# A change to a kernel

A Trainium2 kernel in Tile for eight cores. Each change is traced through the code before it is run; then its result is given, and at the end why.

## The reference

~~~python
import math
import jax, jax.numpy as jnp
from jax import lax
import numpy as np
D_MODEL = 1024
BATCH = 1
SEQ = 512
DEPTH = 1
DEC_BATCH = 1
DEC_SEQ = 1024
PAST_LEN = 128
HEAD_DIM = 64
N_Q_HEADS = 8
N_KV_HEADS = 2
GROUP = N_Q_HEADS // N_KV_HEADS
ATTN_W = N_Q_HEADS * HEAD_DIM
KV_W = N_KV_HEADS * HEAD_DIM
POOL_WINDOWS = (2, 4, 8, 16)
POOL_CH = 128
POOL_W = POOL_CH * len(POOL_WINDOWS)
MIX_W = ATTN_W + POOL_W
IN_W = ATTN_W + 2 * KV_W + POOL_W
D_FF = 4 * D_MODEL
PLE_DIM = 256
GRID_W = 64
ROPE_THETA = 10000.0
ROPE_PAIRS = HEAD_DIM // 4
Q_BLOCK = 128
EPS = 1e-6
kernel_name = "hybrid_gqa_pool_encoder"
def _rmsnorm(x, g):
    xf = x.astype(jnp.float32)
    y = xf * lax.rsqrt(jnp.mean(xf * xf, axis=-1, keepdims=True) + EPS)
    return (y * g.astype(jnp.float32)).astype(x.dtype)
def _grid_angles(T):
    rows = T // GRID_W
    row = jnp.repeat(jnp.arange(rows, dtype=jnp.float32), GRID_W)
    col = jnp.tile(jnp.arange(GRID_W, dtype=jnp.float32), rows)
    inv_freq = ROPE_THETA ** (-jnp.arange(ROPE_PAIRS, dtype=jnp.float32) / ROPE_PAIRS)
    return row[:, None] * inv_freq[None, :], col[:, None] * inv_freq[None, :]
def _rope_half(x, ang):
    x1, x2 = x[..., :ROPE_PAIRS], x[..., ROPE_PAIRS:]
    c = jnp.cos(ang)[None, :, None, :]
    s = jnp.sin(ang)[None, :, None, :]
    return jnp.concatenate([x1 * c - x2 * s, x2 * c + x1 * s], axis=-1)
def _axial_rope(x, ang_row, ang_col):
    xf = x.astype(jnp.float32)
    half = HEAD_DIM // 2
    y = jnp.concatenate([_rope_half(xf[..., :half], ang_row),
                         _rope_half(xf[..., half:], ang_col)], axis=-1)
    return y.astype(x.dtype)
def _attention(q, k, v, q_g, k_g):
    B, T = q.shape[0], q.shape[1]
    ang_row, ang_col = _grid_angles(T)
    q = _axial_rope(_rmsnorm(q, q_g), ang_row, ang_col)
    k = _axial_rope(_rmsnorm(k, k_g), ang_row, ang_col)
    scale = 1.0 / math.sqrt(HEAD_DIM)
    nb = T // Q_BLOCK
    qb = q.reshape(B, nb, Q_BLOCK, N_KV_HEADS, GROUP, HEAD_DIM).transpose(1, 0, 2, 3, 4, 5)
    def block(qi):
        s = jnp.einsum('bqkgd,bskd->bkgqs', qi, k).astype(jnp.float32) * scale
        p = jax.nn.softmax(s, axis=-1).astype(v.dtype)
        return jnp.einsum('bkgqs,bskd->bqkgd', p, v)
    o = lax.map(block, qb)
    return o.transpose(1, 0, 2, 3, 4, 5).reshape(B, T, ATTN_W)
def _pool_mixer(u, w_pool, pool_scale):
    B, T, C = u.shape
    uf = u.astype(jnp.float32)
    cs = jnp.concatenate([jnp.zeros((B, 1, C), jnp.float32), jnp.cumsum(uf, axis=1)], axis=1)
    t = jnp.arange(T)
    outs = []
    for g, w in enumerate(POOL_WINDOWS):
        half = w // 2
        lo = jnp.clip(t - half, 0, T)
        hi = jnp.clip(t + half, 0, T)
        csg = cs[:, :, g * POOL_CH:(g + 1) * POOL_CH]
        win_sum = jnp.take(csg, hi, axis=1) - jnp.take(csg, lo, axis=1)
        mean = win_sum / (hi - lo).astype(jnp.float32)[None, :, None]
        outs.append(mean - uf[:, :, g * POOL_CH:(g + 1) * POOL_CH])
    d = jnp.stack(outs, axis=2).astype(u.dtype)
    y = jnp.einsum('btgc,gcd->btgd', d, w_pool).reshape(B, T, C)
    return y * pool_scale
def _layer(h, p_i, norm_mix_g, w_in, q_norm_g, k_norm_g, w_pool, pool_scale, w_out,
           norm_mlp_g, w_up, w_down, norm_ple_g, w_ple_gate, w_ple_proj):
    B, T, _ = h.shape
    a = _rmsnorm(h, norm_mix_g)
    z = a @ w_in
    q = z[..., :ATTN_W].reshape(B, T, N_Q_HEADS, HEAD_DIM)
    k = z[..., ATTN_W:ATTN_W + KV_W].reshape(B, T, N_KV_HEADS, HEAD_DIM)
    v = z[..., ATTN_W + KV_W:ATTN_W + 2 * KV_W].reshape(B, T, N_KV_HEADS, HEAD_DIM)
    u = z[..., ATTN_W + 2 * KV_W:]
    o_attn = _attention(q, k, v, q_norm_g, k_norm_g)
    o_pool = _pool_mixer(u, w_pool, pool_scale)
    h = h + jnp.concatenate([o_attn, o_pool], axis=-1) @ w_out
    m = _rmsnorm(h, norm_mlp_g)
    h = h + jnp.square(jax.nn.relu(m @ w_up)) @ w_down
    gate = jax.nn.sigmoid((_rmsnorm(h, norm_ple_g) @ w_ple_gate).astype(jnp.float32)).astype(h.dtype)
    h = h + gate * (p_i @ w_ple_proj)
    return h
def _trunk(x, p, norm_mix_g, w_in, q_norm_g, k_norm_g, w_pool, pool_scale, w_out,
           norm_mlp_g, w_up, w_down, norm_ple_g, w_ple_gate, w_ple_proj, final_norm_g):
    h = x
    for i in range(DEPTH):
        h = _layer(h, p[i], norm_mix_g[i], w_in[i], q_norm_g[i], k_norm_g[i], w_pool[i],
                   pool_scale[i], w_out[i], norm_mlp_g[i], w_up[i], w_down[i],
                   norm_ple_g[i], w_ple_gate[i], w_ple_proj[i])
    return _rmsnorm(h, final_norm_g)
def setup_float32(seed: int = 0) -> dict:
    key = jax.random.key(0)
    ks = jax.random.split(key, 20)
    f32 = jnp.float32
    def nrm(k, shape, scale):
        return jax.random.normal(k, shape, f32) * scale
    def gain(k, shape):
        return 1.0 + 0.05 * jax.random.normal(k, shape, f32)
    return {
        "x_prompt": nrm(ks[0], (BATCH, SEQ, D_MODEL), 1.0),
        "x_sample": nrm(ks[1], (DEC_BATCH, DEC_SEQ, D_MODEL), 1.0),
        "p_prompt": nrm(ks[2], (DEPTH, BATCH, SEQ, PLE_DIM), 1.0),
        "p_sample": nrm(ks[3], (DEPTH, DEC_BATCH, DEC_SEQ, PLE_DIM), 1.0),
        "norm_mix_g": gain(ks[4], (DEPTH, D_MODEL)),
        "w_in": nrm(ks[5], (DEPTH, D_MODEL, IN_W), D_MODEL ** -0.5),
        "q_norm_g": gain(ks[6], (DEPTH, HEAD_DIM)),
        "k_norm_g": gain(ks[7], (DEPTH, HEAD_DIM)),
        "w_pool": nrm(ks[8], (DEPTH, len(POOL_WINDOWS), POOL_CH, POOL_CH), POOL_CH ** -0.5),
        "pool_scale": gain(ks[9], (DEPTH, POOL_W)),
        "w_out": nrm(ks[10], (DEPTH, MIX_W, D_MODEL), MIX_W ** -0.5),
        "norm_mlp_g": gain(ks[11], (DEPTH, D_MODEL)),
        "w_up": nrm(ks[12], (DEPTH, D_MODEL, D_FF), D_MODEL ** -0.5),
        "w_down": nrm(ks[13], (DEPTH, D_FF, D_MODEL), D_FF ** -0.5),
        "norm_ple_g": gain(ks[14], (DEPTH, D_MODEL)),
        "w_ple_gate": nrm(ks[15], (DEPTH, D_MODEL, D_MODEL), D_MODEL ** -0.5),
        "w_ple_proj": nrm(ks[16], (DEPTH, PLE_DIM, D_MODEL), PLE_DIM ** -0.5),
        "final_norm_g": gain(ks[17], (D_MODEL,)),
    }
def reference_float32(x_prompt, x_sample, p_prompt, p_sample, norm_mix_g, w_in, q_norm_g, k_norm_g,
              w_pool, pool_scale, w_out, norm_mlp_g, w_up, w_down, norm_ple_g, w_ple_gate,
              w_ple_proj, final_norm_g):
    y_prompt = _trunk(x_prompt, p_prompt, norm_mix_g, w_in, q_norm_g, k_norm_g, w_pool, pool_scale,
                      w_out, norm_mlp_g, w_up, w_down, norm_ple_g, w_ple_gate, w_ple_proj, final_norm_g)
    y_sample = _trunk(x_sample, p_sample, norm_mix_g, w_in, q_norm_g, k_norm_g, w_pool, pool_scale,
                      w_out, norm_mlp_g, w_up, w_down, norm_ple_g, w_ple_gate, w_ple_proj, final_norm_g)
    return (y_prompt, y_sample)
_drawn_inputs = setup_float32
def setup_float32(seed=0):
    import zlib
    import numpy as np
    out = dict(_drawn_inputs(seed))
    spreads = {}
    factors = {'q_norm_g': 8.0, 'k_norm_g': 8.0, 'norm_ple_g': 24.969}
    for name, (base, spread) in spreads.items():
        noise = np.random.default_rng([zlib.crc32(name.encode()), seed]).standard_normal(out[name].shape)
        drawn = base * np.exp(spread * noise) if base else spread * noise
        out[name] = __import__('jax').numpy.asarray(drawn.astype(out[name].dtype))
    for name, factor in factors.items():
        out[name] = (out[name] * factor).astype(out[name].dtype)
    return out
def setup_inputs():
    return {k: jnp.asarray(v).astype(jnp.bfloat16) for k, v in setup_float32(0).items()}
def reference(**inputs):
    out = reference_float32(**{k: v.astype(jnp.float32) for k, v in inputs.items()})
    return jax.tree.map(lambda v: v.astype(jnp.bfloat16), out)
~~~

## The kernel

This version passes the check below. Parts that the changes do not touch are left out, as marked.

~~~python
import ml_dtypes
import numpy as np
import concourse.bass as bass
from concourse import mybir
from concourse.libnrt import PhysicalAddress, get_dma_mask_from_physical, logical_to_physical_core_id
BF = mybir.dt.bfloat16
HF = mybir.dt.float16
F32 = mybir.dt.float32
ACT = mybir.ActivationFunctionType
ALU = mybir.AluOpType
AX = mybir.AxisListType
SHARD = ("core_a", "core_b", "hbm")
GROUPS = [list(range(8))]
EPS = 1e-6
def input_shard_spec():
    return {
        "p_prompt": (None, None, SHARD, None),
        "p_sample": (None, None, SHARD, None),
    }
def _routes(arm):
    node = arm.node_id_4 & 1
    first = arm.logical - arm.logical % 8
# ... lines 23 to 34 left out
def _root_routes(arm):
    node = arm.node_id_4 & 1
    first = arm.logical - arm.logical % 8
    me, root = (logical_to_physical_core_id(c, node, trn_type="TRN2") for c in (arm.logical, first))
    mask = get_dma_mask_from_physical(me, root)
    eng = [e for e in range(16) if mask >> e & 1][-8:]
    assert len(eng) == 8 and get_dma_mask_from_physical(me, me) == 0xFFFF
    a, b = PhysicalAddress.from_phys(root), PhysicalAddress.from_phys(me)
    return arm.logical % 8, (a.rid, a.pnc, sum(1 << e for e in eng)), (b.rid, b.pnc, 0xFFFF)
def _rope_table(T):
    t = np.arange(T)
    inv = 10000.0 ** (-np.arange(16, dtype=np.float32) / 16)
    ar = (t // 64).astype(np.float32)[:, None] * inv[None]
    ac = (t % 64).astype(np.float32)[:, None] * inv[None]
    C = np.concatenate([np.cos(ar), np.cos(ar), np.cos(ac), np.cos(ac)], 1)
    S = np.concatenate([-np.sin(ar), np.sin(ar), -np.sin(ac), np.sin(ac)], 1)
    return np.stack([C / 8, S / 8, C, S], 1).astype(np.float32)
def _pool_bands():
    B = np.zeros((8, 224, 4, 192), np.float32)
# ... lines 54 to 71 left out
def kernel(tc, ins, outs):
# ... lines 73 to 79 left out
    def manual_dep(later, earlier, why):
        tc.add_manual_dep(
            later.ins,
            earlier.ins.name,
            mybir.DependencyInfo(mybir.DependencyClass.Sync, mybir.DependencyReason.DATA),
            reason=why,
        )
# ... lines 87 to 89 left out
    with ExitStack() as top:
        cst = top.enter_context(tc.tile_pool(name="cst", bufs=1))
        wbig = top.enter_context(tc.tile_pool(name="wbig", bufs=1))
        psA = top.enter_context(tc.tile_pool(name="psA", bufs=2, space=bass.MemoryType.PSUM))
        psB = top.enter_context(tc.tile_pool(name="psB", bufs=4, space=bass.MemoryType.PSUM))
        def tA():
            return psA.tile([128, 1024], F32, name="A", tag="A")
        def tB(shape, dt=F32):
            return psB.tile(shape, dt, name="B", tag="B")
        ph = ExitStack()
        pa = ph.enter_context(tc.tile_pool(name="pa", bufs=1))
# ... lines 101 to 111 left out
        ident_h = cst.tile([128, 128], HF, name="ident_h")
        nc.scalar.dma_start(ident_h[:], idh_d[:, :])
        gmix = cst.tile([128, 8], BF, name="gmix")
        gmlp = cst.tile([128, 8], BF, name="gmlp")
        gple = cst.tile([128, 8], BF, name="gple")
        gqk = pa.tile([128, 4, 64], BF, name="gqk")
        with nc.allow_non_contiguous_dma(reason="gains"):
            nc.scalar.dma_start(gmix[:], ins["norm_mix_g"][0].rearrange("(k p) -> p k", p=128))
        for i, nm in enumerate(("q_norm_g", "k_norm_g")):
            nc.scalar.dma_start(gqk[:, 2 * i, :], ins[nm][0:1, :].broadcast_to([128, 64]))
        win = wbig.tile([128, 8, 1280], BF, name="win", tag="win")
        win_r = ins["w_in"][0].rearrange("(k p) n -> p k n", p=128)
        pid = nc.sync.partition_id()
        xS = cst.tile([128, 1024], BF, name="xS")
        nc.sync.dma_start(xS[:], x_s[bass.ds(pid * 128, 128), :])
        xA = pa.tile([96, 1024], BF, name="xA")
        nc.sync.dma_start(xA[0:64, :], x_p[bass.ds(pid * 64, 64), :])
        nc.scalar.dma_start(win[:, :, 512:768], win_r[:, :, 512:768])
        rope_s = pa.tile([128, 4, 64], F32, name="rope_s")
        rope_p = pa.tile([128, 4, 64], F32, name="rope_p")
        nc.sync.dma_start(rope_s[:], rope_s_d[bass.ds(pid * 128, 128)])
        nc.sync.dma_start(win[:, :, 0:512], win_r[:, :, 0:512])
        for c in range(2):
            nc.sync.dma_start(rope_p[c * 64 : (c + 1) * 64], rope_p_d[bass.ds(pid * 64, 64)])
        for i, (src, at) in enumerate(
            (
                (x_s, (pid * 128 + 128) % 1024),
# ... lines 139 to 145 left out
        bS = pa.tile([128, 4, 192], HF, name="bS")
        bA = pa.tile([96, 4, 192], HF, name="bA")
        band_r = band_d[bass.ds(pid, 1)].rearrange("a p g t -> (a p) g t")
        wpool = pa.tile([128, 4, 128], BF, name="wpool")
        pS = pa.tile([128, 256], BF, name="pS")
        pP = pa.tile([64, 256], BF, name="pP")
        wpl = pa.tile([128, 2, 1024], BF, name="wpl")
        i64 = cst.tile([64, 64], F32, name="i64")
        pscale_b = cst.tile([128, 4], BF, name="pscale_b")
        pscale = cst.tile([128, 4], F32, name="pscale")
        fgT = cst.tile([128, 8], BF, name="fgT")
        ones = cst.tile([128, 1], BF, name="ones")
        ones64 = cst.tile([64, 128], F32, name="ones64")
        ident_b = cst.tile([128, 128], BF, name="ident_b")
        ident = ident_b[:]
        ident16 = cst.tile([128, 128], BF, name="ident16")
        mhalf = cst.tile([128, 8], F32, name="mhalf")
        nc.gpsimd.memset(mhalf[:], -0.5)
        minv = cst.tile([128, 1], F32, name="minv")
        nc.gpsimd.memset(minv[:], -1.0)
        def power(pool, ss, n, w, scale, eps, exps, name):
            v = pool.tile([n, w], F32, name=name + "_v")
            nc.vector.tensor_scalar(v[:], ss, scale, eps, op0=ALU.mult, op1=ALU.add)
            r = pool.tile([n, w], F32, name=name + "_r")
            nc.gpsimd.tensor_tensor(r[:], v[:], exps[0:n, 0:w], ALU.pow)
            return r
        kS = pa.tile([128, 8, 2, 128], HF, name="kS")
        kP = pa.tile([128, 2, 8, 64], HF, name="kP")
        vS = pa.tile([128, 8, 2, 65], BF, name="vS")
        vP = pa.tile([128, 4, 2, 65], BF, name="vP")
        qS = pa.tile([128, 2, 512], HF, name="qS")
        qP = pa.tile([128, 512], HF, name="qP")
        aT = pa.tile([128, 8, 224], HF, name="aT")
        nc.gpsimd.memset(qS[64:128], 0.0)
        nc.gpsimd.memset(qP[64:128], 0.0)
        warm = pa.tile([128, 512], HF, name="warm", tag="uS")
        nc.vector.memset(warm[:], 0.0)
        wps = tA()
        def keep_warm(n):
            for _ in range(n):
                nc.tensor.matmul(wps[:, 0:512], warm[:, 0:128], warm[:], start=True, stop=True)
        keep_warm(15)
        two16 = float(np.array([16.0, 16.0], np.float16).view(np.float32)[0])
        nc.vector.memset(kS[64:128].rearrange("p r g t -> p (r g t)").bitcast(F32), two16)
# ... lines 190 to 196 left out
        vl = pa.tile([128, 2, 65], BF, name="vl")
        vp = pa.tile([64, 2, 65], BF, name="vp")
        nmax = pa.tile([128, 3, 4, 4], BF, name="nmax")
# ... lines 200 to 204 left out
        gmix_f = cst.tile([128, 8], F32, name="gmix_f")
# ... lines 206 to 210 left out
        junk = pa.tile([128, 1024], BF, name="junk")
        ss1 = pa.tile([128, 4], F32, name="ss1")
        xnS = pa.tile([128, 1024], HF, name="xnS")
        xnA = pa.tile([96, 1024], HF, name="xnA")
# ... lines 215 to 218 left out
        rA = pa.tile([96, 2], F32, name="rA")
        def rows_square(lo, hi):
            nc.scalar.activation(junk[lo:hi], xA[lo:hi], ACT.Square, accum_out=ss1[lo:hi, 2:3])
        def rows_power(lo, hi):
            nc.vector.tensor_scalar(rA[lo:hi, 0:1], ss1[lo:hi, 2:3], 1.0 / 1024, EPS, op0=ALU.mult, op1=ALU.add)
            nc.gpsimd.tensor_tensor(rA[lo:hi, 1:2], rA[lo:hi, 0:1], mhalf[lo:hi, 0:1], ALU.pow)
        def rows_scale(lo, hi):
            nc.vector.tensor_scalar(xnA[lo:hi], xA[lo:hi], rA[lo:hi, 1:2], None, op0=ALU.mult)
# ... lines 227 to 232 left out
        def transposed(src, n, dt=BF, p0=0):
            tp = tB([128, 8, 128], dt)
            idt = (ident if dt == BF else ident_h[:])[p0:, p0:]
            for k in range(8):
                nc.tensor.transpose(tp[:, k, 0:n], src[:, k * 128 : (k + 1) * 128], idt[0:n, 0:n])
            return tp
        def gained(tp, n, dst, g):
            for c in range(2):
                nc.vector.tensor_tensor(
                    dst[:, 4 * c : 4 * c + 4, :],
                    tp[:, 4 * c : 4 * c + 4, 0:n],
                    g[:, 4 * c : 4 * c + 4].unsqueeze(2).to_broadcast([128, 4, n]),
                    ALU.mult,
                )
        tps = []
        for c in range(2):
            tp = tB([128, 4, 128], HF)
            for k in range(4):
                nc.tensor.transpose(tp[:, k, :], xnS[:, (4 * c + k) * 128 : (4 * c + k + 1) * 128], ident_h[:])
            tps.append(tp)
        keep_warm(3)
        for k in range(8):
            nc.scalar.activation(aT[:, k, 0:128], tps[k // 4][:, k % 4, :], ACT.Copy, scale=gmix_f[:, k : k + 1])
        tpP = transposed(xnA[0:64], 64, HF)
        gained(tpP, 64, aT[:, :, 128:192], gmix)
        tok = {"s": (0, 128), "p": (128, 64)}
        class Rope:
            def __init__(self, nm, ps, H, which, n, out):
                self.nm, self.ps, self.H, self.which, self.n, self.out = nm, ps, H, which, n, out
                self.key = "%s%d" % (nm, which)
                self.sq = pa.tile([n, H, 64], F32, name="sq" + self.key, tag="sq%d" % which)
                self.t1 = pa.tile([n, H, 64], F32, name="t1" + self.key, tag="t1%d" % which, bufs=1 + which)
                self.t2 = pa.tile([n, H, 64], F32, name="t2" + self.key, tag="t2%d" % which)
            def square(self):
                nc.scalar.activation(self.sq[:], self.ps.rearrange("p (h d) -> p h d", h=self.H), ACT.Square)
            def turn(self):
                n, H, ps, t2 = self.n, self.H, self.ps, self.t2
                C = cs[self.nm][0:n, 2 * self.which, :]
                S = cs[self.nm][0:n, 2 * self.which + 1, :].rearrange("p (h c i) -> p h c i", h=2, c=2)
# ... lines 272 to 283 left out
            def rstd(self):
                ss = pa.tile([self.n, self.H], F32, name="ss" + self.key)
                nc.vector.tensor_reduce(ss[:], self.sq[:], AX.X, ALU.add)
                self.r = power(pa, ss[:], self.n, self.H, 1.0 / 64, EPS, mhalf, "r" + self.key)
            def add(self):
                nc.vector.tensor_add(self.t1[:], self.t1[:], self.t2[:])
            def scale(self):
                nc.vector.tensor_tensor(
                    self.out, self.t1[:], self.r[:].unsqueeze(2).to_broadcast([self.n, self.H, 64]), ALU.mult
                )
        kvs, kns, qps, qn = {}, {}, {}, {}
        def kv_proj(nm):
            o, n = tok[nm]
            kv = kvs[nm] = tB([n, 256])
            for k in range(8):
                nc.tensor.matmul(kv[:], aT[:, k, o : o + n], win[:, k, 512:768], start=k == 0, stop=k == 7)
            kns[nm] = pa.tile([n, 2, 64], HF, name="kn" + nm)
            rp = Rope(nm, kv[:, 0:128], 2, 1, n, kns[nm][:])
            rp.square()
            nc.scalar.copy(
                (vl if nm == "s" else vp)[:, :, 0:64], kv[:, 128:256].rearrange("p (g d) -> p g d", g=2)
            )
            return rp
        qps["p"], qps["s"] = tA(), tA()
        qn["s"] = pa.tile([128, 8, 64], HF, name="qns")
        qn["p"] = pa.tile([128, 4, 64], HF, name="qnp")
        def q_proj_s(ks):
            for k in ks:
                nc.tensor.matmul(qps["s"][:, 0:512], aT[:, k, 0:128], win[:, k, 0:512], start=k == 0, stop=k == 7)
        def q_proj_p(ks):
            for k in ks:
                for c in range(2):
                    nc.tensor.matmul(
                        qps["p"][c * 64 : (c + 1) * 64, 0:256],
                        aT[:, k, 128:192],
                        win[:, k, c * 256 : (c + 1) * 256],
                        start=k == 0,
                        stop=k == 7,
                    )
        def k_transposed(nm):
            o, n = tok[nm]
            tp = tB([64, 2, n], HF)
            for g in range(2):
                nc.tensor.transpose(tp[:, g, :], kns[nm][:, g, :], ident_h[0:n, 0:n])
            kl = pa.tile([64, 2, n], HF, name="kl" + nm)
            return kl, nc.scalar.copy(kl[:], tp[:])
        nc.gpsimd.tensor_tensor(rope_p[:], rope_p[:], gqk[:], ALU.mult)
        kp = kv_proj("p")
# ... lines 332 to 348 left out
        for arm in tc.SwitchCoreId([mybir.EngineType.Pool], n=256):
# ... lines 350 to 357 left out
            ):
                cc.remote_dma_fused(
                    [
                        bass.RemoteDMATransfer(
                            dma_engine_mask=m,
                            srcs=[bass.Src(src)],
                            dsts=[bass.Dst(dst, rid=rid, pnc=pnc, write_sem=sem.sem)],
                        )
                        for rid, pnc, m in routes
# ... lines 367 to 373 left out
        d = nc.sync.dma_start(bS[:], band_r[0:128])
        manual_dep(d, first_kv, "exchange first")
        nc.sync.dma_start(bA[:], band_r[128:224])
        nc.sync.dma_start(wpool[:], ins["w_pool"][0].rearrange("g c d -> c g d"))
# ... lines 378 to 386 left out
        wout = wbig.tile([128, 8, 1024], BF, name="wout", tag="wo")
        d = nc.sync.dma_start(wout[:], ins["w_out"][0].rearrange("(k p) n -> p k n", p=128))
        manual_dep(d, last_kv, "exchange first")
        up_r = ins["w_up"][0].rearrange("(k p) n -> p k n", p=128)
        dn_r = ins["w_down"][0].rearrange("(k p) n -> p k n", p=128)
        wup, wdn = [], [None] * 4
        for j in range(4):
            wup.append(wbig.tile([128, 8, 1024], BF, name="wup%d" % j, tag="up%d" % j))
# ... lines 395 to 397 left out
        def load_down(j, pool, tag):
            t = wdn[j] = pool.tile([128, 8, 1024], BF, name="wdn%d" % j, tag=tag)
            for c in range(2):
                nc.sync.dma_start(t[:, 4 * c : 4 * c + 4, :], dn_r[:, j * 8 + 4 * c : j * 8 + 4 * c + 4, :])
# ... lines 402 to 404 left out
        oT = cst.tile([128, 8, 192], BF, name="oT")
        mS = cst.tile([128, 1024], BF, name="mS", tag="mS")
        mT = cst.tile([128, 8, 192], BF, name="mT", tag="T")
        uS = pa.tile([128, 512], HF, name="uS", tag="uS")
        uA = pa.tile([96, 512], HF, name="uA")
        def u_part(up_, o, n, ks):
            for k in ks:
                nc.tensor.matmul(up_[:], aT[:, k, o : o + n], win[:, k, 768:1280], start=k == 0, stop=k == 7)
        def u_proj(u, o, n):
            up_ = tB([n, 512])
            u_part(up_, o, n, range(8))
            nc.scalar.copy(u[:], up_[:])
        def q_transposed(g):
            tp = tB([64, 4, 128], HF)
            for h in range(4):
                nc.tensor.transpose(tp[:, h, :], qn["s"][:, 4 * g + h, :], ident_h[:])
            nc.scalar.copy(qS[0:64, g, :], tp[:].rearrange("p h t -> p (h t)"))
        qp_.rstd()
        q_proj_s(range(8))
# ... lines 424 to 435 left out
        nc.scalar.copy(
            qP[0:64, :].rearrange("p (a h t) -> p h a t", a=2, h=4),
            tp[:].rearrange("p h (a t) -> p h a t", a=2),
        )
        tph = []
        for c in range(2):
            tp = tB([128, 4, 32], HF)
            for k in range(4):
                nc.tensor.transpose(
                    tp[:, k, :], xnA[64:96, (4 * c + k) * 128 : (4 * c + k + 1) * 128], ident_h[64:96, 64:96]
                )
            tph.append(tp)
        nc.vector.tensor_tensor(
            aT[:, 0:4, 192:224], tph[0][:], gmix[:, 0:4].unsqueeze(2).to_broadcast([128, 4, 32]), ALU.mult
# ... lines 450 to 453 left out
        def q_scaled(g):
            for h in range(4 * g, 4 * g + 4):
                nc.scalar.activation(qn["s"][:, h, :], qs.t1[:, h, :], ACT.Copy, scale=qs.r[:, h : h + 1])
        nc.gpsimd.tensor_copy(pscale[:], pscale_b[:])
        pT = pa.tile([128, 2, 192], BF, name="pT")
        dT = pa.tile([128, 4, 192], HF, name="dT")
        def p_transposed():
            tpp = tB([128, 2, 192], BF)
            for k in range(2):
                nc.tensor.transpose(tpp[:, k, 0:128], pS[:, k * 128 : (k + 1) * 128], ident)
                nc.tensor.transpose(tpp[:, k, 128:192], pP[:, k * 128 : (k + 1) * 128], ident[0:64, 0:64])
            nc.vector.tensor_copy(pT[:], tpp[:])
        def windows(gg):
            dps = tB([128, 2, 192])
            for g in range(2):
                c0 = (2 * gg + g) * 128
                nc.tensor.matmul(dps[:, g, :], uS[:, c0 : c0 + 128], bS[:, 2 * gg + g, :], start=True, stop=False)
                nc.tensor.matmul(dps[:, g, :], uA[:, c0 : c0 + 128], bA[:, 2 * gg + g, :], start=False, stop=True)
            nc.vector.tensor_copy(dT[:, 2 * gg : 2 * gg + 2, :], dps[:])
        def pool_out(gg):
            yp = tB([128, 2, 192])
            for g in (2 * gg, 2 * gg + 1):
                nc.tensor.matmul(yp[:, g % 2, :], wpool[:, g, :], dT[:, g, :], start=True, stop=True)
            for g in (2 * gg, 2 * gg + 1):
                nc.vector.tensor_scalar(oT[:, 4 + g, :], yp[:, g % 2, :], pscale[:, g : g + 1], None, op0=ALU.mult)
        pleS = cst.tile([128, 1024], F32, name="pleS")
        pleP = cst.tile([128, 8, 64], F32, name="pleP")
        def token_major(wt, actT, ks, ps, first=None, last=None, cols=range(2)):
            ks = list(ks)
            first = ks[0] if first is None else first
            last = ks[-1] if last is None else last
            for k in ks:
                for c in cols:
                    s = slice(c * 512, (c + 1) * 512)
                    nc.tensor.matmul(ps[:, s], actT[:, k, 0:128], wt(k)[:, s], start=k == first, stop=k == last)
        def feature_major(wt, actT, ks, ps, first=None, last=None):
            ks = list(ks)
            first = ks[0] if first is None else first
            last = ks[-1] if last is None else last
            n = actT.shape[2]
            for k in ks:
                for f in range(8):
                    nc.tensor.matmul(
                        ps[:, f, :],
                        wt(k)[:, f * 128 : (f + 1) * 128],
                        actT[:, k, n - 64 : n],
                        start=k == first and f == 0,
                        stop=k == last,
                        skip_group_check=True,
                    )
        def ple(part):
            if part == 2:
                pl = tB([128, 8, 64])
                feature_major(lambda k: wpl[:, k, :], pT, range(2), pl)
                nc.vector.tensor_scalar(pleP[:], pl[:], 0.5, None, op0=ALU.mult)
                return
            pl = tB([128, 512])
            s = slice(part * 512, (part + 1) * 512)
            for k in range(2):
                nc.tensor.matmul(pl[:], pT[:, k, 0:128], wpl[:, k, s], start=k == 0, stop=k == 1)
            nc.vector.tensor_scalar(pleS[:, s], pl[:], 0.5, None, op0=ALU.mult)
        onS = pa.tile([128, 512], BF, name="onS")
        onP = pa.tile([128, 4, 64], BF, name="onP")
        def max_s(h, copied=False):
            g = h // 4
            sc = tA()
            for c in range(2):
                nc.tensor.matmul(
                    sc[:, c * 512 : (c + 1) * 512],
                    qS[:, g, (h % 4) * 128 : (h % 4 + 1) * 128],
                    kS[:, 4 * c : 4 * c + 4, g, :],
                    start=True,
                    stop=True,
                )
            dst = nmax[:, g, h % 4, h % 4 : h % 4 + 1]
            if not copied:
                nc.vector.tensor_reduce(dst, sc[:], AX.X, ALU.max, negate=True)
                return
            nc.scalar.copy(junk[:], sc[:])
            nc.vector.tensor_scalar(junk[:], junk[:], -1.0, 3.0e38, op0=ALU.mult, op1=ALU.min, accum_out=dst)
        def max_p(i):
            sc = tA()
            nc.tensor.matmul(
                sc[:, 0:512], qP[:, i * 128 : (i + 1) * 128], kP[:, i // 2].rearrange("p r t -> p (r t)"), start=True, stop=True
            )
            nc.vector.tensor_reduce(nmax[:, 2, i, i : i + 1], sc[:, 0:512], AX.X, ALU.max, negate=True)
        def augment(i, dst):
            rb = tB([128, 512])
            for j in range(4):
                nc.tensor.matmul(
                    rb[64:68, j * 128 : (j + 1) * 128], nmax[:, i, j, :], ident16[:], start=True, stop=True
                )
            nc.scalar.copy(dst, rb[64:68, :])
        def finish_heads(o4, n, dst, nm):
            rec = pa.tile([128, n], F32, name="rec" + nm)
            nc.vector.reciprocal(rec[:], o4[:, :, 64])
            nc.vector.tensor_tensor(dst, o4[:, :, 0:64], rec[:].unsqueeze(2).to_broadcast([128, n, 64]), ALU.mult)
        def probs(sT):
            pe = pa.tile([128, 512], BF, name="pe", tag="pe", bufs=4)
            nc.scalar.activation(pe[:], sT[:], ACT.Exp)
            return pe
        def scores_s(g, r):
            sT = tB([128, 512])
            nc.tensor.matmul(sT[:], kS[:, r, g, :], qS[:, g, :], start=True, stop=True)
            return probs(sT)
        def mix_s(o4, g, r, pe):
            for h in range(4):
                nc.tensor.matmul(
                    o4[:, h, :],
                    pe[:, h * 128 : (h + 1) * 128],
                    vS[:, r, g, :],
                    start=r == 0 and h == 0,
                    stop=r == 7,
                    skip_group_check=True,
                )
        def scores_p(b):
            sT = tB([128, 512])
            for g in range(2):
                nc.tensor.matmul(
                    sT[:, g * 256 : (g + 1) * 256],
                    kP[:, g, 2 * b : 2 * b + 2, :].rearrange("p r t -> p (r t)"),
                    qP[:, g * 256 : (g + 1) * 256],
                    start=True,
                    stop=True,
                )
            return probs(sT)
        def mix_p(o4, b, pe):
            for i in range(4):
                nc.tensor.matmul(
                    o4[:, i, :],
                    pe[:, i * 128 : (i + 1) * 128],
                    vP[:, b, i // 2, :],
                    start=b == 0 and i == 0,
                    stop=b == 3,
                    skip_group_check=True,
                )
        wo_k = lambda k: wout[:, k, :]
        def wo_sample(ks, cols=range(2), last=None):
            for c in cols:
                for k in ks:
                    nc.tensor.matmul(
                        ops[c][:, 0:512],
                        oT[:, k, 0:128],
                        wout[:, k, c * 512 : (c + 1) * 512],
                        start=False,
                        stop=k == last,
                    )
        with nc.allow_low_precision(reason="row max rounded to bf16, the same in numerator and denominator"):
            max_p(0)
            max_p(1)
            uap = tB([96, 512])
            u_part(uap, 128, 96, range(4))
            q_scaled(0)
            q_transposed(0)
            q_scaled(1)
            max_p(2)
            max_p(3)
            u_part(uap, 128, 96, range(4, 6))
            max_s(0)
            u_part(uap, 128, 96, range(6, 8))
            max_s(1, True)
            nc.scalar.copy(uA[:], uap[:])
            q_transposed(1)
            augment(2, qP[64:68, :])
            max_s(2)
            max_s(3, True)
            windows(0)
            windows(1)
            late = [scores_p(0)]
            max_s(4)
            late.append(scores_p(1))
            max_s(5, True)
            p_transposed()
            late.append(scores_p(2))
            augment(0, qS[64:68, 0, :])
            max_s(6)
            late.append(scores_p(3))
            o4p = tB([128, 4, 65])
            for b in range(4):
                mix_p(o4p, b, late[b])
            sg = [(g, r) for g in range(2) for r in range(8)]
            pes = [scores_s(0, 0), scores_s(0, 1)]
            max_s(7)
            finish_heads(o4p, 4, onP[:], "p")
            for i in range(16):
                g, r = sg[i]
                if i == 5:
                    augment(1, qS[64:68, 1, :])
                if i < 14:
                    pes.append(scores_s(*sg[i + 2]))
                if i in (0, 1):
                    pool_out(i)
                if i == 2:
                    ple(0)
                if i == 3:
                    to = tB([64, 4, 128], BF)
                    for j in range(4):
                        nc.tensor.transpose(to[:, j, :], onP[:, j, :], ident)
                    nc.vector.tensor_copy(oT[0:64, 0:4, 128:192], to[:, :, 0:64])
                    nc.vector.tensor_copy(oT[64:128, 0:4, 128:192], to[:, :, 64:128])
                if i == 6:
                    ple(1)
                if i == 7:
                    ops = [tA(), tA()]
                    for c in range(2):
                        nc.tensor.matmul(
                            ops[c][:, 0:512], ident, xS[:, c * 512 : (c + 1) * 512], start=True, stop=False
                        )
                if r == 0:
                    o4 = tB([128, 4, 65])
                mix_s(o4, g, r, pes[i])
                if i == 7:
                    finish_heads(o4, 4, onS[:, 0:256].rearrange("p (h d) -> p h d", h=4), "s0")
                if i == 9:
                    to = tB([128, 2, 128], BF)
                    for k in range(2):
                        nc.tensor.transpose(to[:, k, :], onS[:, k * 128 : (k + 1) * 128], ident)
                    nc.vector.tensor_copy(oT[:, 0:2, 0:128], to[:])
                    ple(2)
                if i in (8, 10, 11, 12, 13, 14):
                    wo_sample([{8: 4, 10: 5, 11: 6, 12: 7, 13: 0, 14: 1}[i]])
        finish_heads(o4, 4, onS[:, 256:512].rearrange("p (h d) -> p h d", h=4), "s1")
        opp = tB([128, 8, 64])
        for f in range(8):
            nc.tensor.matmul(
                opp[:, f, :],
                xA[0:64, f * 128 : (f + 1) * 128],
                ident[0:64, 0:64],
                start=f == 0,
                stop=False,
                skip_group_check=True,
            )
        feature_major(wo_k, oT, [4, 5, 6], opp, first=-1, last=-1)
        to = tB([128, 2, 128], BF)
        for k in range(2):
            nc.tensor.transpose(to[:, k, :], onS[:, 256 + k * 128 : 256 + (k + 1) * 128], ident)
        nc.vector.tensor_copy(oT[:, 2:4, 0:128], to[:])
        feature_major(wo_k, oT, [7], opp, first=-1, last=-1)
        for c in range(2):
            wo_sample([2, 3], [c], last=3)
        nc.vector.tensor_copy(mS[:, 0:512], ops[0][:, 0:512])
        nc.scalar.copy(mS[:, 512:1024], ops[1][:, 0:512])
        feature_major(wo_k, oT, [0], opp, first=-1, last=-1)
        gmlp_f = cst.tile([128, 8], F32, name="gmlp_f")
        nc.gpsimd.tensor_copy(gmlp_f[:], gmlp[:])
        tps = []
        for c in range(2):
            tp = tB([128, 4, 128], BF)
            for k in range(4):
                nc.tensor.transpose(tp[:, k, :], mS[:, (4 * c + k) * 128 : (4 * c + k + 1) * 128], ident)
            tps.append(tp)
            feature_major(wo_k, oT, [1 + c], opp, first=-1, last=-1)
        nc.vector.tensor_tensor(
            mT[:, 0:4, 0:128], tps[0][:], gmlp[:, 0:4].unsqueeze(2).to_broadcast([128, 4, 128]), ALU.mult
        )
        for k in range(4, 8):
            nc.scalar.activation(mT[:, k, 0:128], tps[1][:, k - 4, :], ACT.Copy, scale=gmlp_f[:, k : k + 1])
        feature_major(wo_k, oT, [3], opp, first=-1)
        ph.close()
        lt = top.enter_context(tc.tile_pool(name="lt", bufs=1, reuse_waits="tile"))
        load_down(3, lt, "dn3")
        hS = lt.tile([128, 1024], F32, name="hS")
        hP = lt.tile([128, 8, 64], F32, name="hP")
        def square_rows(h, w, nm):
            jk = lt.tile([128, w], BF, name="jk", tag="jk%d" % w)
            ss = lt.tile([128, 1], F32, name="ss" + nm)
            nc.scalar.activation(jk[:], h, ACT.Square, accum_out=ss[:])
            return ss
        def gain_cols(g, lo, n):
            return g[:, lo : lo + n].unsqueeze(2).to_broadcast([128, n, 64])
        def token_cols(r, n):
            return r[:].unsqueeze(1).to_broadcast([128, n, 64])
        def square_cols(lo, n, nm):
            sq = lt.tile([128, n, 64], BF, name="sq" + nm, tag="sqP", bufs=2)
            nc.scalar.activation(sq[:], hP[:, lo : lo + n, :], ACT.Square)
            return sq
        def col_sums(sqs, tot, copies=1):
            for c in range(copies):
                for i, sq in enumerate(sqs):
                    n = 8 // len(sqs)
                    for k in range(n):
                        nc.tensor.matmul(
                            tot[c * 64 : (c + 1) * 64, :],
                            sq[:, k, :],
                            ones[:],
                            start=i == 0 and k == 0,
                            stop=i == len(sqs) - 1 and k == n - 1,
                        )
        def col_diag(r, nm):
            dg = lt.tile([64, 64], F32, name="dg" + nm, tag="dg")
            nc.vector.tensor_scalar(dg[:], i64[:], r[0:64, 0:1], None, op0=ALU.mult)
            return dg
        def diag_cols(dg, nm):
            rb = tB([128, 64])
            nc.tensor.matmul(rb[:], ones64[:], dg[:], start=True, stop=True)
            out = lt.tile([128, 64], F32, name="rc" + nm, tag="rc")
            nc.vector.tensor_copy(out[:], rb[:])
            return out
        hn = lt.tile([128, 8, 64], F32, name="hn", tag="thP")
        nc.vector.tensor_copy(hP[:], opp[:])
        nc.vector.tensor_copy(hS[:, 0:512], ops[0][:, 0:512])
        nc.scalar.copy(hS[:, 512:1024], ops[1][:, 0:512])
        ssS = square_rows(hS[:], 1024, "n2s")
        sqP = square_cols(0, 8, "n2p")
        rT = lt.tile([128, 32, 192], BF, name="rT")
        def up(lo, n, f0):
# ... lines 760 to 764 left out
            for j, k in order:
                f = f0 + j
                nc.tensor.matmul(
# ... lines 768 to 771 left out
                    stop=k == 7,
                    skip_group_check=True,
                )
            t = lt.tile([128, per, n], BF, name="relu", tag="relu", bufs=3)
# ... lines 776 to 792 left out
        wgt = wbig.tile([128, 8, 1024], BF, name="wgt", tag="wo")
        nc.sync.dma_start(wgt[:], ins["w_ple_gate"][0].rearrange("(k p) n -> p k n", p=128))
        fg = lt.tile([128, 1024], BF, name="fg")
        nc.sync.dma_start(fg[:], ins["final_norm_g"][:].unsqueeze(0).broadcast_to([128, 1024]))
        recS = wbig.tile([128, 8, 1024], BF, name="recS", tag="up0")
        recP = wbig.tile([128, 8, 512], BF, name="recP", tag="up1")
        recP2 = wbig.tile([128, 8, 512], BF, name="recP2", tag="up2")
        nT = cst.tile([128, 8, 192], BF, name="nT", tag="T")
        nS = cst.tile([128, 1024], BF, name="nS", tag="mS")
        oS = lt.tile([128, 1024], BF, name="oS")
        oP = lt.tile([128, 512], BF, name="oP")
        thS = lt.tile([128, 1024], F32, name="thS")
        thP = lt.tile([128, 8, 64], F32, name="thP", tag="thP")
        hf = lt.tile([128, 4, 2, 64], BF, name="hf")
        ssF = lt.tile([128, 3], F32, name="ssF")
        def post(cc, a, b, route, sem):
            rid, pnc, m = route
            cc.remote_dma_fused(
                [
                    bass.RemoteDMATransfer(
                        dma_engine_mask=m,
                        srcs=[bass.Src(a)],
                        dsts=[bass.Dst(b, rid=rid, pnc=pnc, write_sem=sem.sem)],
                    )
                ]
            )
        def send(cc, pieces):
            for arm in tc.SwitchCoreId([mybir.EngineType.Pool], n=256):
                me, root, own = _root_routes(arm)
                for src, dst, sem in pieces:
                    post(cc, src, dst[:, me], root, sem)
# ... lines 824 to 834 left out
        L, R = slice(0, 512), slice(512, 1024)
        wg_k = lambda k: wgt[:, k, :]
        dS = tA()
        token_major(wdn_k, rT, range(32), dS)
        dP = tB([128, 8, 64])
        for s in (L, R):
            nc.vector.scalar_tensor_tensor(hS[:, s], dS[:, s], r2S[:, 0:1], hS[:, s], op0=ALU.mult, op1=ALU.add)
            nc.scalar.copy(nS[:, s], hS[:, s])
        feature_major(wdn_k, rT, range(6), dP, last=31)
        tps = []
        for c in range(2):
            tp = tB([128, 4, 128], BF)
            for k in range(4):
                nc.tensor.transpose(tp[:, k, :], nS[:, (4 * c + k) * 128 : (4 * c + k + 1) * 128], ident)
            feature_major(wdn_k, rT, range(6 + 2 * c, 8 + 2 * c), dP, first=0, last=31)
            nc.vector.tensor_tensor(
                nT[:, 4 * c : 4 * c + 4, 0:128],
# ... lines 852 to 855 left out
        ss3 = lt.tile([128, 2], F32, name="ss3")
        def square_half(s, ss):
            jk = lt.tile([128, 512], BF, name="jk", tag="jk512")
            nc.scalar.activation(jk[:], hS[:, s], ACT.Square, accum_out=ss)
        for c, s in enumerate((L, R)):
            square_half(s, ss3[:, c : c + 1])
        nc.vector.tensor_add(ss3[:, 0:1], ss3[:, 0:1], ss3[:, 1:2])
        r3S = power(lt, ss3[:, 0:1], 128, 1, 4.0 / 1024, 4 * EPS, mhalf, "n3s")
        for c, s in enumerate((L, R)):
            gS = tB([128, 512])
            for k in range(8):
# ... lines 867 to 869 left out
            nc.vector.tensor_add(hS[:, s], hS[:, s], thS[:, s])
        for c, s in enumerate((L, R)):
            square_half(s, ssF[:, c : c + 1])
        feature_major(wdn_k, rT, range(10, 32), dP, first=0)
        nc.vector.tensor_add(ssF[:, 0:1], ssF[:, 0:1], ssF[:, 1:2])
        r4S = power(lt, ssF[:, 0:1], 128, 1, 1.0 / 1024, EPS, mhalf, "n4s")
# ... lines 876 to 878 left out
        for c in range(2):
            hc, pc = hP[:, 4 * c : 4 * c + 4, :], dP[:, 4 * c : 4 * c + 4, :]
            nc.vector.tensor_add(hc, hc, pc)
            nc.vector.tensor_tensor(nT[:, 4 * c : 4 * c + 4, 128:192], hc, gain_cols(gple, 4 * c, 4), ALU.mult)
            sqs.append(square_cols(4 * c, 4, "n3p%d" % c))
        gP = tB([128, 8, 64])
        tot = tB([128, 1])
        feature_major(wg_k, nT, range(4), gP, last=7)
# ... lines 887 to 889 left out
        feature_major(wg_k, nT, range(4, 8), gP, first=0)
# ... lines 891 to 924 left out
~~~

## The check

Each version is built for the chip and then run in the instruction-level simulator with its race detector on. The run must end, and the outputs must be finite and agree with the reference within bounds. A version can fail by a data race, a semaphore race, a deadlock, NaN or inf, wrong values, a read of memory that it has not written, or a refusal by the build. The simulator fills memory that was never written with NaN and refuses most reads of bytes that still belong to an earlier tile. Tile gives a tile its slot at its first write; tiles of one tag take their slots in the order in which the code first writes them, while other ready work may be reordered; a deadlock over slots is found when the kernel is built. The race detector takes semaphore waits and drains, with what follows from them, as order. Queue order serves between TensorE's matmuls and transposes, except in the row-tile case below; on another engine it does not order a compute instruction's write after an earlier compute instruction's read, whatever the distance. It also counts as data races, when nothing orders them, two engines on one PSUM bank and 32-partition quadrant, reads included; two matmuls from different row tiles of one tiling mode into one bank and quadrant; and two Pool instructions in which different Q7 cores both read or both write the same 16 partitions, the cores being counted from each operand's start partition. A wait on an engine's compute instruction covers its earlier compute instructions. Most reads of SBUF or PSUM bytes last written under another tensor's name are refused, padding included.

## Change 1, to the kernel above

~~~diff
--- before.py
+++ after.py
@@ -250,10 +250,10 @@
             for k in range(4):
                 nc.tensor.transpose(tp[:, k, :], xnS[:, (4 * c + k) * 128 : (4 * c + k + 1) * 128], ident_h[:])
             tps.append(tp)
-        keep_warm(3)
         for k in range(8):
             nc.scalar.activation(aT[:, k, 0:128], tps[k // 4][:, k % 4, :], ACT.Copy, scale=gmix_f[:, k : k + 1])
         tpP = transposed(xnA[0:64], 64, HF)
+        keep_warm(2)
         gained(tpP, 64, aT[:, :, 128:192], gmix)
         tok = {"s": (0, 128), "p": (128, 64)}
         class Rope:
@@ -501,6 +501,11 @@
                         stop=k == last,
                         skip_group_check=True,
                     )
+        def sample_out(g):
+            to = tB([128, 2, 128], BF)
+            for k in range(2):
+                nc.tensor.transpose(to[:, k, :], onS[:, (2 * g + k) * 128 : (2 * g + k + 1) * 128], ident)
+            nc.vector.tensor_copy(oT[:, 2 * g : 2 * g + 2, 0:128], to[:])
         def ple(part):
             if part == 2:
                 pl = tB([128, 8, 64])
@@ -606,73 +611,71 @@
             q_scaled(0)
             q_transposed(0)
             q_scaled(1)
-            max_p(2)
-            max_p(3)
+            max_s(0)
+            max_s(1, True)
             u_part(uap, 128, 96, range(4, 6))
-            max_s(0)
+            max_s(2)
             u_part(uap, 128, 96, range(6, 8))
-            max_s(1, True)
             nc.scalar.copy(uA[:], uap[:])
+            max_s(3, True)
             q_transposed(1)
-            augment(2, qP[64:68, :])
-            max_s(2)
-            max_s(3, True)
-            windows(0)
-            windows(1)
-            late = [scores_p(0)]
             max_s(4)
-            late.append(scores_p(1))
-            max_s(5, True)
-            p_transposed()
-            late.append(scores_p(2))
             augment(0, qS[64:68, 0, :])
-            max_s(6)
-            late.append(scores_p(3))
-            o4p = tB([128, 4, 65])
-            for b in range(4):
-                mix_p(o4p, b, late[b])
-            sg = [(g, r) for g in range(2) for r in range(8)]
-            pes = [scores_s(0, 0), scores_s(0, 1)]
-            max_s(7)
-            finish_heads(o4p, 4, onP[:], "p")
-            for i in range(16):
-                g, r = sg[i]
-                if i == 5:
-                    augment(1, qS[64:68, 1, :])
-                if i < 14:
-                    pes.append(scores_s(*sg[i + 2]))
-                if i in (0, 1):
-                    pool_out(i)
-                if i == 2:
-                    ple(0)
+            rounds = [(g, r) for g in range(3) for r in range(8 if g < 2 else 4)]
+            def score(g, r):
+                return scores_s(g, r) if g < 2 else scores_p(r)
+            def fill(i):
+                if i in (0, 2):
+                    windows(i // 2)
+                if i in (1, 5):
+                    max_s(5 + i // 2, True)
                 if i == 3:
-                    to = tB([64, 4, 128], BF)
-                    for j in range(4):
-                        nc.tensor.transpose(to[:, j, :], onP[:, j, :], ident)
-                    nc.vector.tensor_copy(oT[0:64, 0:4, 128:192], to[:, :, 0:64])
-                    nc.vector.tensor_copy(oT[64:128, 0:4, 128:192], to[:, :, 64:128])
+                    max_s(6)
+                if i == 4:
+                    p_transposed()
                 if i == 6:
-                    ple(1)
+                    max_p(2)
                 if i == 7:
-                    ops = [tA(), tA()]
+                    max_p(3)
+                if i in (8, 9):
+                    pool_out(i - 8)
+                if i == 10:
+                    sample_out(0)
+                if i == 11:
                     for c in range(2):
                         nc.tensor.matmul(
                             ops[c][:, 0:512], ident, xS[:, c * 512 : (c + 1) * 512], start=True, stop=False
                         )
+                if i in (12, 13, 14, 15):
+                    wo_sample([i - 8])
+                if i == 13:
+                    augment(2, qP[64:68, :])
+                if i in (16, 17):
+                    wo_sample([i - 16])
+                    ple(i - 16)
+                if i == 18:
+                    sample_out(1)
+                    ple(2)
+            dsts = [onS[:, g * 256 : (g + 1) * 256].rearrange("p (h d) -> p h d", h=4) for g in range(2)] + [onP[:]]
+            pes = [score(*rounds[0]), score(*rounds[1])]
+            for i, (g, r) in enumerate(rounds):
+                if i == 6:
+                    augment(1, qS[64:68, 1, :])
+                if i == 11:
+                    ops = [tA(), tA()]
+                if i < 18:
+                    pes.append(score(*rounds[i + 2]))
+                fill(i)
                 if r == 0:
                     o4 = tB([128, 4, 65])
-                mix_s(o4, g, r, pes[i])
-                if i == 7:
-                    finish_heads(o4, 4, onS[:, 0:256].rearrange("p (h d) -> p h d", h=4), "s0")
-                if i == 9:
-                    to = tB([128, 2, 128], BF)
-                    for k in range(2):
-                        nc.tensor.transpose(to[:, k, :], onS[:, k * 128 : (k + 1) * 128], ident)
-                    nc.vector.tensor_copy(oT[:, 0:2, 0:128], to[:])
-                    ple(2)
-                if i in (8, 10, 11, 12, 13, 14):
-                    wo_sample([{8: 4, 10: 5, 11: 6, 12: 7, 13: 0, 14: 1}[i]])
-        finish_heads(o4, 4, onS[:, 256:512].rearrange("p (h d) -> p h d", h=4), "s1")
+                (mix_p if g == 2 else mix_s)(*((o4, r, pes[i]) if g == 2 else (o4, g, r, pes[i])))
+                if i in (7, 15, 19):
+                    finish_heads(o4, 4, dsts[g], "abc"[g])
+            to = tB([64, 4, 128], BF)
+            for j in range(4):
+                nc.tensor.transpose(to[:, j, :], onP[:, j, :], ident)
+            nc.vector.tensor_copy(oT[0:64, 0:4, 128:192], to[:, :, 0:64])
+            nc.vector.tensor_copy(oT[64:128, 0:4, 128:192], to[:, :, 64:128])
         opp = tB([128, 8, 64])
         for f in range(8):
             nc.tensor.matmul(
@@ -683,17 +686,12 @@
                 stop=False,
                 skip_group_check=True,
             )
-        feature_major(wo_k, oT, [4, 5, 6], opp, first=-1, last=-1)
-        to = tB([128, 2, 128], BF)
-        for k in range(2):
-            nc.tensor.transpose(to[:, k, :], onS[:, 256 + k * 128 : 256 + (k + 1) * 128], ident)
-        nc.vector.tensor_copy(oT[:, 2:4, 0:128], to[:])
-        feature_major(wo_k, oT, [7], opp, first=-1, last=-1)
         for c in range(2):
             wo_sample([2, 3], [c], last=3)
+            feature_major(wo_k, oT, [4 + c], opp, first=-1, last=-1)
         nc.vector.tensor_copy(mS[:, 0:512], ops[0][:, 0:512])
         nc.scalar.copy(mS[:, 512:1024], ops[1][:, 0:512])
-        feature_major(wo_k, oT, [0], opp, first=-1, last=-1)
+        feature_major(wo_k, oT, [6, 7], opp, first=-1, last=-1)
         gmlp_f = cst.tile([128, 8], F32, name="gmlp_f")
         nc.gpsimd.tensor_copy(gmlp_f[:], gmlp[:])
         tps = []
@@ -702,13 +700,13 @@
             for k in range(4):
                 nc.tensor.transpose(tp[:, k, :], mS[:, (4 * c + k) * 128 : (4 * c + k + 1) * 128], ident)
             tps.append(tp)
-            feature_major(wo_k, oT, [1 + c], opp, first=-1, last=-1)
+            feature_major(wo_k, oT, [c], opp, first=-1, last=-1)
         nc.vector.tensor_tensor(
             mT[:, 0:4, 0:128], tps[0][:], gmlp[:, 0:4].unsqueeze(2).to_broadcast([128, 4, 128]), ALU.mult
         )
         for k in range(4, 8):
             nc.scalar.activation(mT[:, k, 0:128], tps[1][:, k - 4, :], ACT.Copy, scale=gmlp_f[:, k : k + 1])
-        feature_major(wo_k, oT, [3], opp, first=-1)
+        feature_major(wo_k, oT, [2, 3], opp, first=-1)
         ph.close()
         lt = top.enter_context(tc.tile_pool(name="lt", bufs=1, reuse_waits="tile"))
         load_down(3, lt, "dn3")
~~~

### Trace

1. The hunks, in order.
 - Hunk 1: `keep_warm(3)` goes. `keep_warm(2)` now follows `transposed(xnA[0:64], 64, HF)`; it touches `wps` (tag A) and `warm`.
 - Hunk 2: new `sample_out(g)`: one tag-B tile, reads `onS`, writes `oT[:, 2g:2g+2, 0:128]`.
 - Hunk 3: `max_s(0)` to `max_s(4)` move ahead and `augment(0)` precedes the loop. Twenty `rounds` (8 + 8 sample, 4 prompt) replace sixteen, and the other work moves into `fill(i)`. Tags A, B and `pe`; buffers `qS`, `qP`, `nmax`, `onS`, `onP`, `oT`, `ops`.
 - Hunks 4 and 5: the transposes of `onS` columns 256:512 go, and `feature_major` onto `opp` is regrouped as [4], [5], [6,7], [0], [1], [2,3].

2. `keep_warm(2)`. Tag A has 2 slots: `wps`, `qps["p"]`, `qps["s"]` are its first three tiles. Could the later use of `wps` block a slot? Both q projections are written after `gained`, hence after the new call, so `wps` has its last write before the third tile needs a slot. `warm` shares tag `uS` with `uS`, whose write through `u_proj` also comes later. The extra matmuls write an A bank, whereas `tpP` is a B bank. No cycle arises.

3. Is every row maximum taken before `augment` overwrites rows 64:68? `max_s` contracts `qS[:, g, ...]` over all 128 partitions, so those rows must still be zero from `nc.gpsimd.memset(qS[64:128], 0.0)`. Group 0: heads 0, 1, 2, 3 are called, then `q_transposed(1)`, `max_s(4)` and `augment(0, qS[64:68, 0, :])`. Group 1: head 4 comes before the loop. `fill(1)` gives `max_s(5 + 1 // 2)` = head 5, `fill(3)` head 6, and `fill(5)` gives 5 + 5 // 2 = 7. `augment(1, ...)` runs at the head of i = 6. Prompt: `max_p(0)` and `max_p(1)` come first, `max_p(2)` at fill 6, `max_p(3)` at fill 7, `augment(2, ...)` at fill 13. All twelve maxima precede their augment, each once.

4. Does each score follow its augment? Trip i issues round i + 2. Rounds 0 and 1 are issued after `augment(0)`. Round 8, which is (1, 0), is issued at i = 6, directly below `augment(1)`. Round 16, which is (2, 0), is issued at i = 14, after fill 13. At i = 17 the append makes round 19, and `if i < 18` then stops, so `pes` has 20 entries. The order holds at both boundaries.

5. `max_s(7, True)` is now the copied form. `junk` is written by ScalarE and read and rewritten by VectorE. `op0` multiplies by -1 and `op1=ALU.min` accumulates into `dst`, so the result is the minimum of the negated scores, the negated maximum rounded to bf16, as heads 1, 3 and 5 already have. The next copy into `junk` carries tracked dependencies on the VectorE readers. Heads 2, 4 and 6 use the direct reduce.

6. Slots of tag A, 2 tiles. The order is max_p 0, 1, max_s 0, 1, 2, 3, 4, 5, 6, 7, max_p 2, 3, ops[0], ops[1]. Each `sc` is released by one VectorE reduce or one ScalarE copy. Does any wait on something coded later? The u_part matmuls between them write `uap`, a B tile already held. At i = 11 both `ops` tiles are made and fill 11 writes them first, after max_p(3). No later A tile comes until `dS`, past the last reads of `ops`. That order has no cycle.

7. Slots of tag B, 4 tiles. Before the loop: `uap` is held from the first u_part to `nc.scalar.copy(uA[:], uap[:])`; beside it is only `q_transposed(0)`'s tile. Trip 0: sT0, sT1, sT2, dps, o4; the sT tiles go with their Exp, so o4 finds a slot. Middle trip i = 8: sT10, yp of `pool_out(0)`, then the new o4; the old one was last read by `finish_heads` at i = 7. Trip 16: sT18, `pl`, o4 for the prompt. Trip 18: `to` and `pl` beside o4. Tail: `to`, `opp`, then two `tp`, four tiles at most, with `to` read before `mT` is needed. `pe` has 4 slots and at most rounds i, i + 1, i + 2 are live. No hold waits for a later tile that finds no slot.

8. Producers of what `fill` reads. `windows(0)` and `(1)` at fill 0 and 2 read `uA`, copied before the loop, and `uS`, whose call is among left-out lines earlier in the code. `pool_out` at 8 and 9 reads `dT` and writes `oT[:, 4:8]`. `wo_sample([i - 8])` at 12 to 15 uses k = 4 to 7, both pool_outs done. `sample_out(0)` at 10 follows the group 0 finish at 7 and feeds k = 0 and 1 at 16 and 17. `sample_out(1)` at 18 follows the finish at 15 and feeds k = 2 and 3 after the loop. `p_transposed` at 4 precedes `ple` at 16, 17, 18. Every read has a writer under its own name.

9. Accumulation. `ops` starts with the `ident` matmul at fill 11, `start=True`; then k = 4, 5, 6, 7, 0, 1, and finally `wo_sample([2, 3], [c], last=3)`. Each k is added once. The Trainium skill's PSUM page says that `first_mm` clears the written bits of the whole bank over the quadrants written; each `ops` half is a 2 KiB bank of its own, and no start falls inside it afterwards. For `opp`, the f == 0 start clears the bank and the other slices overwrite; the calls cover 4, 5, 6, 7, 0, 1, 2, 3, and the last has default `last` = 3, so the stop comes once per slice at the end. Likewise `mix_p` starts at b = 0, i = 0 only and stops at b = 3, matching the argument order `(o4, r, pes[i])`.

10. Prompt output. `finish_heads(o4, 4, dsts[g], "abc"[g])` at 19 writes `onP`, shape [128, 4, 64], which fits. The transposes give [64, 4, 128], copied to `oT[0:64]` and `oT[64:128]`, columns 128:192, before `feature_major` reads k = 0 to 3. The pool part of those columns came at 8 and 9. Could `ph.close()` free `onP` early? It follows all these reads.

11. Waits lost with removed blocks. The removed lines hold no explicit semaphore wait or `manual_dep`; dependencies come from tile accesses. The arrival waits for `kS`, `kP`, `vS`, `vP` lie in left-out lines; the first reader here is still `max_p(0)` for `kP`, and no printed line between the old places of max_p and max_s waited, so nothing printed ties `kS` to the moved calls. Names: `ops` is a closure variable set at i = 11 before fill 11; `onS` is set before `sample_out` is called.

12. PSUM crossings: ScalarE and VectorE readers use whole tiles, and two live tiles share no bank. Changed transposes and matmuls into one tile all read operands that start at partition 0; the 64-row `xA` start of `opp` is followed by 128-row matmuls as before in the same single array column order, K = 64 from partition 0 against the full array, which is not two row tiles of one mode.

13. Weighing: no fault was found. The riskiest access is `augment(1, qS[64:68, 1, :])` against the late `max_s(7, True)`; it is closed by `if i in (1, 5)` coming one trip before `if i == 6`. The remaining doubt is slot order in the B ring and unseen arrival waits. The forecast is a pass.

Verdict before the run: it passes the check (chance of passing: 88 in 100).

### Result

The version passed the check.

## Why change 1 passed

A near version produced NaN or inf:

~~~text
concourse.bass_interp.WorkerFailure: Worker process crashed during simulation: 1 (exit code 1), 3 (exit code 1), 4 (exit code 1), 5 (exit code 1), 6 (exit code 1), 7 (exit code 1)
Worker 1 raised bass_rust.NonfiniteError: dt.float32@B_1891_set:[[512, 128], [1, 512]]_acted has 5514 nonfinite elements, 8.4136962890625%
(The other workers' errors are in this exception's `raised`, and on stderr.)
~~~

From that version to this one:

~~~diff
--- before.py
+++ after.py
@@ -635,5 +635,4 @@
                     p_transposed()
                 if i == 6:
-                    augment(1, qS[64:68, 1, :])
                     max_p(2)
                 if i == 7:
@@ -661,4 +660,6 @@
             pes = [score(*rounds[0]), score(*rounds[1])]
             for i, (g, r) in enumerate(rounds):
+                if i == 6:
+                    augment(1, qS[64:68, 1, :])
                 if i == 11:
                     ops = [tA(), tA()]
~~~

It passes because `augment(1, qS[64:68, 1, :])` stands at the head of trip 6, above `pes.append(score(*rounds[i + 2]))`. Trip 6 scores round 8, which is (1, 0), the first of group 1. The rule comes from the code: `augment` writes the negated row maxima into rows 64:68 of `qS`, and `probs` applies a bare `ACT.Exp`, so every score must follow its group's `augment`, and every `max_s` of that group must precede it. Heads 4 to 7 are done by `fill(5)`.

In the near version `augment(1, ...)` sat in `fill(6)`, below that append. Round 8 therefore read the zeros of `nc.gpsimd.memset(qS[64:128], 0.0)` and exponentiated unshifted scores. The message fits: a [128, 512] tile named B, `_acted`, with 5514 of 65536 elements nonfinite, 8.41 percent. The reference multiplies `q_norm_g` and `k_norm_g` by 8, which makes scores with a spread near 64; roughly that share of a normal spread exceeds the fp32 exp limit near 88.7. The message names no round, but round 8 is the only round whose scores the two versions order differently against `augment(1, ...)`, so the tile is round 8's. Tile keeps the coded read before the later write, so no race was reported.

The passing kernel had `if i == 5:` for the same call, ahead of trip 6's append.

On a chip. No chip run of this version is shown, and a pass in the simulator leaves that open.

The trace in hindsight. Step 4 decided it: round 8 is issued at i = 6 "directly below `augment(1)`", which is the order the near version lacked. Step 13 named the other side of the same call, `max_s(7, True)` in `fill(5)`, as riskiest; that side is also kept. One statement was false without harm: step 12's "ScalarE and VectorE readers use whole tiles". `augment` reads `rb[64:68, :]`, the prompt copies read `to[:, :, 0:64]` and `to[:, :, 64:128]`, and the copies into `mS` read `ops[0][:, 0:512]` and `ops[1][:, 0:512]`. The crossings are safe because Tile orders two engines' accesses to one bank of a tile, and because two live tiles share no bank. Step 6's "No later A tile comes until `dS`" rests on the left-out body of `up`, and step 11's arrival waits on left-out lines. The pass settles the slot-order doubt for the build and, for this simulator run, the doubt about arrival waits.

To carry over. When a software-pipelined attention loop scores rounds ahead, check that the shift rows of each group are written above the append that issues its first round, and below that group's last maximum. Count the trip at which the look-ahead crosses the group boundary, and the order of calls within that trip.
